# A change to a kernel

A Trainium2 kernel in raw Bass. Each change is traced through the code before it is run; then its result is given, and at the end why.

## The inputs

From the reference program:

~~~python
D_MODEL = 1024
BATCH = 1
SEQ = 512
DEPTH = 1
CHUNK = 64
Q_BLOCK = 128
NORM_EPS = 1e-6
MLA_HEADS = 8
MLA_Q_RANK = 384
MLA_KV_RANK = 256
MLA_NOPE = 64
MLA_ROPE = 32
MLA_QK_DIM = MLA_NOPE + MLA_ROPE
MLA_V = 64
ROPE_THETA = 10000.0
FOX_HEADS = 8
FOX_HEAD_DIM = 64
FOX_WIDTH = FOX_HEADS * FOX_HEAD_DIM
SSM_HEADS = 16
SSM_HEAD_DIM = 64
SSM_INNER = SSM_HEADS * SSM_HEAD_DIM
SSM_GROUPS = 2
SSM_STATE = 128
SSM_CONV = 4
SSM_XBC = SSM_INNER + 2 * SSM_GROUPS * SSM_STATE
D_FF = 2816
FFN_CONV = 3
N_BRANCH = 3
MLA_OUT = MLA_HEADS * MLA_V
MLA_IN = MLA_Q_RANK + MLA_KV_RANK + MLA_ROPE
FOX_IN = 3 * FOX_WIDTH + FOX_HEADS
SSM_IN = SSM_INNER + SSM_XBC + SSM_HEADS
GATE_IN = N_BRANCH * D_MODEL
D_IN = MLA_IN + FOX_IN + SSM_IN + GATE_IN
PLE_DIM = 256
BRANCH_WIDTH = D_MODEL // 2
N_BRANCH_2 = 4
SG_BLOCK = 128
SG_GROUPS = 4
SG_WIDTH = BRANCH_WIDTH
GLA_HEADS = 4
GLA_DK = 64
GLA_DV = BRANCH_WIDTH // GLA_HEADS
GLA_RANK = 16
GLA_TAU = 16.0
ATT_HEADS = 8
ATT_BAND = 9
def setup_inputs(seed=0):
    out = dict(first_inputs(seed))
    for name, value in second_inputs(seed + 1).items():
        if name != "x":
            out[name + "_2"] = value
    return out
def setup_inputs(seed=0):
    import zlib
    import numpy as np
    out = dict(_drawn_inputs(seed))
    spreads = {}
    factors = {'norm_mix_g': 3.041,
     'b_gate': 8.0,
     'mla_q_norm_g': 8.0,
     'mla_kv_norm_g': 8.0,
     'mla_q_gain': 8.0,
     'mla_k_gain': 8.0,
     'fox_q_gain': 8.0,
     'fox_k_gain': 8.0,
     'ssm_conv_b': 22.78,
     'ssm_D': 180.979,
     'ssm_norm_g': 20.242,
     'norm_ffn_g': 3.566,
     'ffn_conv_b': 7.219,
     'sg_ln_g_2': 42.073,
     'sg_ln_b_2': 172.765,
     'gla_b_a_2': 5.881,
     'gla_norm_g_2': 37.459,
     'conv_dw_b_2': 19.132,
     'conv_ln_g_2': 145.233,
     'conv_ln_b_2': 200.0,
     'b_gate_2': 29.6,
     'norm3_g_2': 200.0,
     'b_ple_gate_2': 200.0,
     'norm1_g_2': 2.783,
     'sg_b_2': 29.363,
     'gla_w_a2_2': 3.502,
     'att_rel_bias_2': 24.466,
     'norm2_g_2': 8.0,
     'p_2': 8.0,
     'w_ple_gate_2': 8.0,
     'w_ple_2': 8.0}
    for name, (base, spread) in spreads.items():
        noise = np.random.default_rng([zlib.crc32(name.encode()), seed]).standard_normal(out[name].shape)
        drawn = base * np.exp(spread * noise) if base else spread * noise
        out[name] = __import__('jax').numpy.asarray(drawn.astype(out[name].dtype))
    for name, factor in factors.items():
        out[name] = (out[name] * factor).astype(out[name].dtype)
    return out
~~~

## The kernel

This version passes the check below. Parts that the changes do not touch are left out, as marked.

~~~python
from contextlib import ExitStack
import numpy as np
import concourse.bass as bass
from concourse import mybir
F32 = mybir.dt.float32
F32R = mybir.dt.float32r
I32 = mybir.dt.int32
ALU = mybir.AluOpType
ACT = mybir.ActivationFunctionType
AX = mybir.AxisListType.X
P = 128
EPS = 1e-6
# ... lines 13 to 16 left out
def build(nc, A, out):
    S, DM = A["x"].shape[1:]
    NT = S // P
# ... lines 20 to 25 left out
    SH = A["ssm_D"].shape[1]
# ... lines 27 to 39 left out
        for cc in range(2):
# ... lines 41 to 45 left out
    SCAN_GATES = [[x] for x in order[2:11]]
# ... lines 47 to 50 left out
    with ExitStack() as ctx:
        def sb(name, shape, dt=F32):
            return ctx.enter_context(nc.sbuf_tensor(name, shape, dt))
        def sem(name):
            return ctx.enter_context(nc.semaphore(name))
# ... lines 56 to 78 left out
        ident = sb("ident", [P, P])
        ones = sb("ones", [P, P])
        with ExitStack() as again:
            mask_r = again.enter_context(nc.sbuf_tensor("mask_r", [P, S], F32R))
# ... lines 83 to 97 left out
        drow = sb("drow", [P, SH])
        pick = sb("pick", [P, SH])
        unit = sb("unit", [P, 1], F32R)
        ps = [ctx.enter_context(nc.psum_tensor(f"ps{i}", [P, 512], F32)) for i in range(NB)]
        def split_at(off, *shape):
            return at(off, *shape, area=arena_r)
# ... lines 104 to 106 left out
        def split_rows(tag, n):
            if tag == "G1":
                if n < 2:
                    return split_beside(0, 4, S), split_beside(4 * S, 4, S)
                return split_at(16384, KT, S), split_at(20480, KT, S)
            return split_at(8192 + 2048 * (n % 2), 4, S), split_at(12288 + 2048 * (n % 2), 4, S)
        def whole_row(tag, n, k):
            if tag == "G1" and n == 2:
                return at(12288, NT, KT, P)[:, :, k, :]
            return at(2048 * n + k * S, S).rearrange("p (t i) -> p t i", t=NT)
        def gate_places(tag):
            if tag == "G1":
                return at(0, 1, 4, S), at(4096, KT, S), split_at(8192, KT, S), split_at(12288, KT, S)
            return at(20480, 2, 4, S), at(16384, KT, S), split_at(0, KT, S), split_at(4096, KT, S)
# ... lines 121 to 129 left out
        def plain(ap):
            return ap.bitcast(F32)
# ... lines 132 to 139 left out
        def bc(ap, shape):
            return ap.to_broadcast(shape)
# ... lines 142 to 176 left out
        diagonals_ready = sem("diagonals_ready")
# ... lines 178 to 196 left out
        act_ready = sem("act_ready")
        y_split = sem("y_split")
        sum_ready = sem("sum_ready")
        prod_ready = sem("prod_ready")
        merged_ready = sem("merged_ready")
        sgu_out = sem("sgu_out")
        conf_out = sem("conf_out")
        x_ready = sem("x_ready")
        h_ready = sem("h_ready")
        ssm_rows = sem("ssm_rows")
        ssm_exp = sem("ssm_exp")
        decay_ready = sem("decay_ready")
        mix_ready = sem("mix_ready")
        xdt_ready = sem("xdt_ready")
        yc_ready = sem("yc_ready")
        yn_ready = sem("yn_ready")
        rel_in = sem("rel_in")
        rel_tab = sem("rel_tab")
        rel_out = sem("rel_out")
        rel_tiles = sem("rel_tiles")
        load_in = sem("load_in")
        pool_zero = sem("pool_zero")
        gate_bias_ready = sem("gate_bias_ready")
        decay_sums_ready = sem("decay_sums_ready")
        decay_exps_ready = sem("decay_exps_ready")
        decayed_keys_ready = sem("decayed_keys_ready")
        gla_out_ready = sem("gla_out_ready")
        sgu_values_ready = sem("sgu_values_ready")
        sgu_weights_ready = sem("sgu_weights_ready")
        conv_centred = sem("conv_centred")
        conv_squared = sem("conv_squared")
        conv_added = sem("conv_added")
        conv_scaled = sem("conv_scaled")
        conv_root_ready = sem("conv_root_ready")
        xw_ready = sem("xw_ready")
        xd_ready = sem("xd_ready")
        ssm_rs = sem("ssm_rs")
        ple_gates_ready = sem("ple_gates_ready")
        rel_dram = nc.dram_tensor("rel_dram", [HEADS, 640], F32, kind="Internal").ap()
        col = {}
        place = []
        def param(name, ap, n):
            start = place[-1][1] + place[-1][2] if place else 0
            if start // P != (start + n - 1) // P:
# ... lines 241 to 299 left out
        slabs = []
        release = []
        stage_slabs = []
        XN, JUNK = 16384, 20480
        TAPS = A["conv_dw_w_2"].shape[1]
        FIRST_TAPS = 8
        TAP_ORDER = [(j, c) for cs in ((0, 1), (2, 3)) for j in range(FIRST_TAPS) for c in cs]
        TAP_ORDER += [(j, c) for j in range(FIRST_TAPS, TAPS) for c in range(4)]
        TAPS_SLAB, LAST_TAPS = 10, 10
        BIAS = 14336
        GLU, CONV = 23040, 6144
        first_params = [p for p in place if p[1] < P]
        slab_of = {}
        def use(eng, name):
            eng.wait_ge(pe_done, DONE[name])
            return ps[HOME[name][0]]
        def freed(ins, name):
            ins.then_inc(bank_free[HOME[name][0]], 1)
        def taken(eng, name):
# ... lines 319 to 324 stand in the diff
        @block.tensor
        def _(pe):
            parts = [0]
            def bank(name, counted=True, pinned=None, hold=False):
                if pinned is None:
                    pinned = ring.pop(0)
                    if not hold:
                        ring.append(pinned)
                HOME[name] = (pinned, uses[pinned])
                if counted:
                    DONE[name] = len(DONE) + 1
                slab_of[name] = len(slabs) - 1
                if uses[pinned]:
                    pe.wait_ge(bank_free[pinned], uses[pinned])
                uses[pinned] += 1
                return ps[pinned]
            ring, uses = list(range(NB)), [0] * NB
            def slab(kt, cols, *pieces):
                i = len(slabs)
# ... lines 344 to 353 left out
            def gemm_f(name, w, kt, c0, tiles, src, n0=0, between=None):
                for c in range(tiles):
                    b = bank((name, n0 + c))
                    for k in range(kt):
                        sl = slice(c0 + c * P, c0 + (c + 1) * P)
# ... lines 359 to 413 left out
            def gemm_f_by_halves(name, w, tiles, between=None):
                banks = [bank((name, c), counted=False) for c in range(tiles)]
                for half in range(2):
# ... lines 417 to 420 left out
                    cols = slice(half * S // 2, (half + 1) * S // 2)
# ... lines 422 to 429 left out
            def pair(off, tiles):
                return split_at(off, tiles, S), split_at(off + tiles * S, tiles, S)
# ... lines 432 to 436 left out
            def norm_half(half):
                tag, n, _ = norm_now
                pe.wait_ge(xn_ready, NT * n + 2 * half + 2)
                for i in range(KT // 2):
                    b = bank((tag, half, i))
                    for k in (2 * i, 2 * i + 1):
                        for t in range(2):
                            tr = pe.transpose(b[:, (k % 2) * 2 * P + t * P:(k % 2) * 2 * P + (t + 1) * P],
                                              at(XN, NT, DM)[:, 2 * half + t, k * P:(k + 1) * P], ident[:, :])
                    tr.then_inc(pe_done, 1)
            def attention(tags, first, lhs, rhs, v, p, pts, ready, beside_scores=None):
                ring[:] = [b for b in ring if b != PAIR_BANK]
                steps = len(tags) * STEPS
                def turns(step):
                    tag, j, pair, t = step_of(tags, step)
                    for r in (2 * j, 2 * j + 1):
# ... lines 453 to 455 left out
                        for kb in range(t + 1):
                            tr = pe.transpose(b[:, (c + kb) * P:(c + kb + 1) * P],
                                              weights(p, r)[:, kb * P:(kb + 1) * P], ident[:, :])
# ... lines 459 to 508 left out
            def turn_head(tag, which, h, src, d):
                b = bank((tag, which, h))
                for t in range(NT):
                    tr = pe.transpose(b[0:d, t * P:(t + 1) * P], src[:, t, h, 0:d], ident[:, :])
# ... lines 513 to 517 left out
            def pe_init():
                pe.wait_ge(consts, 1)
                pe.wait_ge(gain_in, 16)
                pe.transpose(bank("gain")[:, 0:KT], rows[0:KT, 0, :], ident[0:KT, 0:KT]).then_inc(pe_done, 1)
            def pe_mla():
                def first_parameters():
                    pe.wait_ge(first_params_in, 16 * (len(first_params) - 1))
                    pe.transpose(bank(("par", 0))[:, 0:P], rows[:, 0, :], ident[:, :]).then_inc(pe_done, 1)
                for i in range(2):
# ... lines 527 to 532 left out
                    if i == 0:
                        pe.wait_ge(params_in, 16 * (len(place) - len(first_params)))
                        for j in range(1, NPAR):
                            b = bank(("par", j))
                            pe.transpose(b[:, 0:P], rows[:, j, :], ident[:, :]).then_inc(pe_done, 1)
# ... lines 538 to 544 left out
                for t in range(NT):
                    tr = pe.transpose(b[:, t * ROPE:(t + 1) * ROPE], at(1024, S)[0:ROPE, t * P:(t + 1) * P],
                                      ident[0:ROPE, 0:ROPE])
# ... lines 548 to 551 left out
                for j, k in enumerate((0, 3)):
                    for t in range(NT):
                        mm = pe.matmul(b[:, 4 * j + t:4 * j + t + 1], sq[:, k, t * P:(t + 1) * P],
                                       ones[:, 0:1], start=True, stop=True)
# ... lines 556 to 574 left out
                for t in range(NT):
                    tr = pe.transpose(b[:, t * HEADS:(t + 1) * HEADS], Fc[0:HEADS, t * P:(t + 1) * P],
                                      ident[0:HEADS, 0:HEADS])
# ... lines 578 to 599 left out
            def pe_ssm():
                acc = at(21512, 3, S)
                full = A["w_in"][0].rearrange("(k p) n -> p k n", p=P)
                def turn_conv(c):
# ... lines 604 to 606 left out
                    for t in range(NT):
                        tr = pe.transpose(b[:, t * P:(t + 1) * P], src[:, t * P:(t + 1) * P], ident[:, :])
# ... lines 609 to 614 left out
                for t in range(NT):
                    tr = pe.transpose(b[:, t * P:(t + 1) * P], SS[:, t * P:(t + 1) * P], ident[:, :])
                tr.then_inc(pe_done, 1)
                b = bank("cdec")
                for t in range(NT):
                    mm = pe.matmul(b[:, t * SH:(t + 1) * SH], EB[0:SH, t, :], ident[0:SH, 0:SH],
# ... lines 621 to 630 left out
                for x in PRE_GATES:
                    gate_slab("G1", *x)
                BC, Bt = at(16384, 4, S), at(18432, NT, 256)
                xdt, xw, St, M = at(20480, DM), at(21504, DM), at(22528, DM), at(23552, 2, 4, P)
                pe.wait_ge(act_ready, 12)
                def yturn(t):
                    for half in range(2):
                        b = bank(("yT", t, half))
                        pe.wait_ge(yn_ready, t + 1)
                        for k in range(4):
                            tr = pe.transpose(b[:, k * P:(k + 1) * P],
                                              at(12288, NT, DM)[:, t, (4 * half + k) * P:(4 * half + k + 1) * P],
                                              ident[:, :])
                        tr.then_inc(pe_done, 1)
                for t in range(NT):
                    tok = slice(t * P, (t + 1) * P)
                    b = bank(("cb", t))
                    for g in range(2):
                        mm = pe.matmul(b[:, g * P:(g + 1) * P], BC[:, g, tok], BC[:, 2 + g, tok],
# ... lines 650 to 660 stand in the diff
                        for g in range(2):
                            b = bank(("yo", t, g))
                            pe.matmul(b[:, :], BC[:, 2 + g, tok], St[:, g * 512:(g + 1) * 512],
                                      start=True, stop=True).then_inc(pe_done, 1)
                    if t < NT - 1:
                        for g in range(2):
                            b = bank(("up", t, g))
                            if g == 0:
                                pe.wait_ge(xw_ready, t + 1)
                            pe.matmul(b[:, :], Bt[:, t, g * P:(g + 1) * P], xw[:, g * 512:(g + 1) * 512],
                                      start=True, stop=True).then_inc(pe_done, 1)
                    arow(0)
                    for n, kind, cc, j in SCAN_GATES[2 * t]:
                        gate_slab("G1", n, kind, cc, j, lambda: arow(1))
                    pe.wait_ge(xdt_ready, t + 1)
                    for q in range(4):
                        if q % 2 == 0:
                            b = bank(("yd", t, q // 2))
                        pe.wait_ge(mix_ready, 4 * t + q + 1)
# ... lines 680 to 687 left out
                        if q == 1:
# ... lines 689 to 693 left out
                            for n, kind, cc, j in SCAN_GATES[2 * t + 1]:
                                gate_slab("G1", n, kind, cc, j, small_products)
                for n, kind, cc, j in SCAN_GATES[2 * NT]:
                    gate_slab("G1", n, kind, cc, j)
# ... lines 698 to 719 left out
            def branches(tag):
                if tag == "G1":
# ... lines 722 to 726 left out
            def pe_gates1():
                for n, kind, cc, j in REST_GATES:
                    gate_slab("G1", n, kind, cc, j)
# ... lines 730 to 763 left out
            def pe_band():
# ... lines 765 to 773 left out
                def part(h):
                    return slice(64 * (h % 2), 64 * (h % 2) + 64)
# ... lines 776 to 779 left out
            def pe_gla():
# ... lines 781 to 801 left out
                for c in range(2):
                    b = bank(("kd", c))
                    for t in range(NT):
                        tr = pe.transpose(b[:, t * P:(t + 1) * P], kd[:, c, t * P:(t + 1) * P], ident[:, :])
# ... lines 806 to 808 left out
                def updates(c0):
                    taken(pe, ("kd", 1))
                    taken(pe, ("gv", NT - 1, 0))
                    for c in range(c0, c0 + 4, 2):
                        two = [bank(("upd", c)), bank(("upd", c + 1))]
                        for pair in range(2):
                            for j in range(2):
                                rs = slice(64 * j, 64 * j + 64)
                                mm = pe.matmul(two[j][:, pair * 256:(pair + 1) * 256],
                                               kz[rs, c // 2, j, pair * P:(pair + 1) * P],
                                               v[rs, c // 2, pair * 256:(pair + 1) * 256], start=True, stop=True)
# ... lines 820 to 860 left out
                for t in range(NT):
                    pe.wait_ge(gla_out_ready, t + 1)
                    for k in range(4):
                        tr = pe.transpose(banks[k][:, t * P:(t + 1) * P], o[:, t, k * P:(k + 1) * P], ident[:, :])
                        if t == NT - 1:
                            tr.then_inc(pe_done, 1)
            def pe_sgu():
# ... lines 868 to 871 left out
                for g in range(4):
                    tr = pe.transpose(b[:, g * P:(g + 1) * P], sw[:, g, :], ident[:, :])
# ... lines 874 to 896 left out
            def column_sums(name, src, nth):
                b = bank(name)
                pe.wait_ge(conv_added, nth)
                pe.matmul(b[:, :], ones[:, :], src, start=True, stop=True).then_inc(pe_done, 1)
# ... lines 901 to 908 left out
            def pe_ple():
                pt, pin = pair(0, 2), at(7168, NT, 256)
                for half in range(2):
                    gemm_t_long("pg", A["w_ple_gate_2"][0].rearrange("(k p) n -> p k n", p=P), 512 * half, hnt, half,
                                between=(lambda t: norm_half(1) if t == 1 else None) if half == 0 else None)
                    if half == 0:
                        pe.wait_ge(load_in, 16 * 7)
                        for k in range(2):
                            b = bank(("pT", k))
                            for t in range(NT):
                                tr = pe.transpose(b[:, t * P:(t + 1) * P], pin[:, t, k * P:(k + 1) * P], ident[:, :])
# ... lines 920 to 946 left out
        def _(sp):
            def parameters():
# ... lines 949 to 959 left out
                sp.dma_start(hb[96:96 + SH, 1:2], A["ssm_dt_bias"].rearrange("l h -> h l"), allow_slow_non_contiguous=True).then_inc(small_in, 16)
                sp.dma_start(hb[0:SH, 2:3], A["ssm_A_log"].rearrange("l h -> h l"), allow_slow_non_contiguous=True).then_inc(small_in, 16)
# ... lines 962 to 994 left out
        def _(pool):
            chain = [0]
            def link(ins):
                chain[0] += 1
                ins.then_inc(pool_chain, 1)
                pool.wait_ge(pool_chain, chain[0])
# ... lines 1001 to 1010 left out
            def pool_init():
# ... lines 1012 to 1014 left out
                link(pool.memset(ident[:, :], 0.0))
                link(pool.affine_select(out=ident[:, :], in_=ident[:, :], compare_op=ALU.not_equal, fill=1.0,
                                        base=0, pattern=[[-1, P]], channel_multiplier=1))
                link(pool.memset(ones[:, :], 1.0))
                link(pool.affine_select(out=tri[:, :], in_=ones[:, :], compare_op=ALU.is_ge, fill=0.0,
                                        base=0, pattern=[[1, P]], channel_multiplier=-1))
                chunk_mask()
                pool.memset(hb[:, 6:7], EPS)
                for i in range(ROPE // 2):
                    last = pool.memset(invf[:, i:i + 1], float(np.float32(1.0) / np.float32(
                        np.float32(10000.0) ** (np.float32(2 * i) / np.float32(ROPE)))))
                last.then_inc(consts, 1)
            def pool_ssm():
                pool.memset(at(19456, S), 0.0).then_inc(pool_zero, 1)
                pool.memset(at(20480, 2, 516)[:, :, 0:3], 0.0).then_inc(pool_zero, 1)
                xt, xw = at(12288, NT, DM), at(21504, DM)
                TS = at(19968, NT, P)
                HQ = [P, SH, HD]
                def hv(ap):
                    return ap.rearrange("p (h d) -> p h d", d=HD)
                taken(pool, ("xtok", 9))
                taken(pool, "ss")
                pool.wait_ge(act_ready, 12)
# ... lines 1038 to 1052 stand in the diff
                        if t > 0:
                            use(pool, ("up", t - 1, 1))
                        pool.tensor_tensor(hv(xw), hv(x), bc(TS[:, t, 64:64 + SH].unsqueeze(2), HQ), ALU.mult)\
                            .then_inc(xw_ready, 1)
                    pool.wait_ge(xdt_ready, t + 1)
                    if t < NT - 1:
# ... lines 1059 to 1065 stand in the diff
                    pool.wait_ge(sums_inverted, first + step + 1)
                    s = 2 * (step % STEPS) + 1
                    pool.tensor_scalar(weights(p, s), weights(p, s), rowinv[:, s:s + 1], None, ALU.mult)\
                        .then_inc(odd_weights_ready, 1)
            def pool_ffn1():
                pool.memset(at(12288, 4, 516)[:, :, 0:2], 0.0).then_inc(pool_zero, 1)
            def pool_gla():
                pool.memset(at(16384, NT, 2, 256), 0.0).then_inc(pool_zero, 1)
                pool.memset(at(8192, 4, S), 0.0).then_inc(pool_zero, 1)
            def pool_norm1():
                pool.wait_ge(rel_tab, 1)
                pool.dma_start(rel_dram, at(512, 640)[0:HEADS, :]).then_inc(rel_out, 16)
                pool.wait_ge(rel_out, 16)
            def pool_convin():
                taken(pool, ("ai", NT - 1, 3))
                link(pool.memset(mask[:, :], 0.0))
                pool.memset(mask[64:P, S - 64:S], -NEG).then_inc(mask_ready, 1)
                pool.wait_ge(mask_ready, 3)
                bias = at(BIAS, HEADS, 512)
# ... lines 1085 to 1094 left out
        def _(act):
# ... lines 1096 to 1098 left out
            def split(upto):
                while made[0] < min(upto + 1, len(slabs)):
                    j = made[0]
                    n = slabs[j][0] * slabs[j][1]
                    act.wait_ge(slab_in[j % RING], 16 * loaded(j))
                    act.activation(WH[:, j % RING, 0:n], W[:, j % RING, 0:n], ACT.Copy).then_inc(slab_hi, 1)
                    made[0] += 1
            def split_piece(j, q):
                assert made[0] == j
                n = slabs[j][0] * slabs[j][1] // 4
                sl = slice(q * n, q * n + n)
# ... lines 1110 to 1119 left out
            def link(ins):
                chain[0] += 1
                ins.then_inc(act_chain, 1)
                act.wait_ge(act_chain, chain[0])
# ... lines 1124 to 1137 left out
            def act_norm(n, gain, tag=None):
                def evict(half):
                    cols = slice(half * S // 2, (half + 1) * S // 2)
# ... lines 1141 to 1162 left out
                act.activation(hb[:, 7:8], ones[:, 0:1], ACT.Sqrt)
# ... lines 1164 to 1195 left out
            def act_mla():
                cg, sq = split_at(2048, 5, S), at(15360, 5, S)
                taken(act, ("par", 0))
                for i in range(5):
# ... lines 1200 to 1203 left out
                    if i == 1:
                        split(slab_of["c", 2] + 1)
                        act.wait_ge(cos_arg, 1)
                        act.activation(hb[0:SH, 5:6], hb[0:SH, 2:3], ACT.Exp)
                        act.activation(cosin[:, :, :, :], cosin[:, :, :, :], ACT.Sin).then_inc(cos_done, 1)
                b = result(("c", 5))
                freed(act.activation(at(1024, S)[0:96 + SH, :], b[0:96 + SH, :], ACT.Copy), ("c", 5))
# ... lines 1211 to 1222 left out
                for half in range(2):
                    for t in range(NT):
                        b = result(("ukv", t, half))
                        bv = b[:, :].rearrange("p (h d) -> p h d", h=4)
                        hs = slice(4 * half, 4 * half + 4)
# ... lines 1228 to 1264 left out
                act.activation(at(6144, S)[0:SH, :], at(1024, S)[96:96 + SH, :], ACT.Identity, bias=hb[96:96 + SH, 1:2],
# ... lines 1266 to 1281 left out
            def act_ssm():
                SZ = at(8192, NT, DM)
                raw, acc, BC = at(20480, 2, 516), at(21512, 3, S), at(16384, 4, S)
                SS, w = at(19456, S), at(24576, S)[0:SH, :]
# ... lines 1286 to 1288 left out
                softplus(at(6144, S)[0:SH, :], at(6656, S)[0:SH, :])
                rows_high("G1", 0)
                act.wait_ge(ssm_rows, 1)
                for t in range(NT):
                    tok = slice(t * P, (t + 1) * P)
                    act.activation(w[:, tok], SS[0:SH, tok], ACT.Exp, scale=-1.0,
                                   bias=SS[0:SH, (t + 1) * P - 1:(t + 1) * P])
                act.activation(SS[96:96 + SH, :], SS[0:SH, :], ACT.Exp).then_inc(ssm_exp, 1)
# ... lines 1297 to 1313 left out
                for x in PRE_GATES:
                    gate_out("G1", *x)
                tmp, xt = at(24576, 2, 512), at(12288, NT, DM)
                def decay(i):
                    taken(act, ("ai", i // 4, i % 4))
                    act.activation(tmp[:, i % 2, :], tmp[:, i % 2, :], ACT.Exp).then_inc(decay_ready, 1)
                def sum_squares(t):
                    act.wait_ge(x_ready, t + 1)
                    act.activation(SZ[:, t, :], xt[:, t, :], ACT.Square, accum_out=stat[:, t:t + 1])\
                        .then_inc(ssq_ready, 1)
                    root(stat[:, t:t + 1])
                def scale(t):
                    act.wait_ge(ssm_rs, t + 1)
                    act.activation(xt[:, t, :], xt[:, t, :], ACT.Copy, scale=stat[:, t:t + 1]).then_inc(yn_ready, 1)
                for t in range(NT):
                    if t > 0:
                        sum_squares(t - 1)
                    decay(4 * t)
                    if t > 0:
                        scale(t - 1)
                    decay(4 * t + 1)
# ... lines 1335 to 1340 stand in the diff
                    if t == 2:
                        rows_high("G1", 1)
                sum_squares(NT - 1)
                scale(NT - 1)
                for n, kind, cc, j in SCAN_GATES[2 * NT]:
                    gate_out("G1", n, kind, cc, j)
            GATES = {"G1": ("b_gate", 0, 3), "G2": ("b_gate2", KT, 4)}
            def rows_high(tag, n):
                kt = 8 if (tag, n) == ("G1", 2) else 4
                before = n - 2 if tag == "G2" else 0 if (tag, n) == ("G1", 1) else -1
                if before >= 0:
                    result(((tag, "b", before, 1), 3))
                if (tag, n) == ("G1", 2):
                    taken(act, ("yT", NT - 1, 1))
                ys = split_rows(tag, n)[0]
                for k in range(kt):
                    act.activation(in_tiles(ys[:, k, :]), whole_row(tag, n, k), ACT.Copy).then_inc(hi_ready, 1)
            def gate_out(tag, n, kind, cc, j):
                bname, sums, count = GATES[tag]
# ... lines 1360 to 1362 left out
                if kind == "g":
                    if (tag, n, cc, j) == ("G1", 0, 0, 0):
# ... lines 1365 to 1372 left out
                cs = range(4) if (tag, n) != ("G1", 2) else (2 * j, 2 * j + 1)
# ... lines 1374 to 1379 left out
            def act_gates1():
                for n, kind, cc, j in REST_GATES:
                    if (n, kind, cc, j) == (2, "g", 0, 0):
                        rows_high("G1", 2)
                        taken(act, (("G1", "b", 1, 1), 3))
                        xr = A["x"][0].rearrange("(t p) d -> p t d", p=P)
                        act.dma_start(X[:, :, :], xr).then_inc(x_again, 16)
                    gate_out("G1", n, kind, cc, j)
# ... lines 1388 to 1396 left out
            def act_ffn1(i0, i1):
                raw, acc, p, hh = at(12288, 2, 2, 516), at(14352, 2, 2, S), at(16400, 2, S), split_at(0, i1 - i0, S)
# ... lines 1399 to 1433 left out
            def act_gla():
# ... lines 1435 to 1464 left out
                for c in range(2):
                    b = result(("gqk", c))
                    for j in range(2):
                        rs = slice(64 * j, 64 * j + 64)
                        ins = act.activation(qz[rs, 2 * c + j, :], b[rs, :], ACT.Copy, scale=64 ** -0.5)
# ... lines 1470 to 1527 left out
            def act_ff2(i0, i1):
                r, hh = at(16384, 3, S), split_at(0, 16, S)
# ... lines 1530 to 1540 left out
            def act_ple():
# ... lines 1542 to 1545 left out
                pt = split_at(0, 2, S)
# ... lines 1547 to 1577 left out
        def _(dve):
# ... lines 1579 to 1582 left out
            def split(upto):
                while made[0] < min(upto + 1, len(slabs)):
                    j = made[0]
                    n = slabs[j][0] * slabs[j][1]
                    dve.wait_ge(slab_hi, j + 1)
                    dve.tensor_tensor(WL[:, j % RING, 0:n], W[:, j % RING, 0:n], plain(WH[:, j % RING, 0:n]),
                                      ALU.subtract).then_inc(slab_lo, 1)
                    made[0] += 1
            pieces = [0]
            def split_piece(j, q, high_made=False):
                assert made[0] == j
                n = slabs[j][0] * slabs[j][1] // 4
                sl = slice(q * n, q * n + n)
# ... lines 1596 to 1600 left out
                ins = dve.tensor_tensor(WL[:, j % RING, sl], W[:, j % RING, sl], plain(WH[:, j % RING, sl]),
# ... lines 1602 to 1614 left out
            def low_of_product(dst, name, scale, hi):
                split(slab_of[name] + 1)
                high()
                freed(dve.scalar_tensor_tensor(dst, ps[HOME[name][0]][:, :], scale, plain(hi), ALU.mult,
                                               ALU.subtract), name)
            def link(ins):
                chain[0] += 1
                ins.then_inc(dve_chain, 1)
                dve.wait_ge(dve_chain, chain[0])
# ... lines 1624 to 1630 left out
            def dve_tables():
# ... lines 1632 to 1639 left out
                link(dve.tensor_tensor(angle[:, 0], bc(posf[:, :].unsqueeze(2), [P, NT, H2]),
                                       bc(invf[:, :].unsqueeze(1), [P, NT, H2]), ALU.mult))
# ... lines 1642 to 1667 left out
                dve.tensor_scalar(hb[0:SH, 4:5], hb[0:SH, 5:6], -1.0, None, ALU.mult).then_inc(par_ready, 1)
# ... lines 1669 to 1673 left out
            def dve_norm(n, gain, tag=None):
                def lows(half, k0=0, k1=KT):
                    cols = slice(half * S // 2, (half + 1) * S // 2)
                    for k in range(k0, k1):
# ... lines 1678 to 1681 left out
                        ins = dve.scalar_tensor_tensor(
                            HL[:, k, cols], ps[HOME[name][0]][:, k % 2 * 256:k % 2 * 256 + 256], pcol(gain, k),
                            plain(HH[:, k, cols]), ALU.mult, ALU.subtract)
# ... lines 1685 to 1766 left out
            def head_norm(T, sq, d, col0, nth):
# ... lines 1768 to 1773 left out
                link(dve.tensor_tensor(Tv, Tv, bc(st.unsqueeze(2), [P, 32, d]), ALU.mult))
            def rope(T, gain, tmp):
                H2 = ROPE // 2
                Tv = T.rearrange("p t h d -> p (t h) d")
                link(dve.tensor_tensor(Tv[:, :, NOPE:DQ], Tv[:, :, NOPE:DQ],
                                       bc(gain[:, :].unsqueeze(1), [P, 32, ROPE]), ALU.mult))
                x1, x2 = T[:, :, :, NOPE:NOPE + H2], T[:, :, :, NOPE + H2:DQ]
                c = bc(cosin[:, 0].unsqueeze(2), [P, NT, HEADS, H2])
                s = bc(cosin[:, 1].unsqueeze(2), [P, NT, HEADS, H2])
# ... lines 1783 to 1789 left out
            def dve_rel_table():
# ... lines 1791 to 1793 left out
                dve.tensor_copy(e8[:, 0:255], bc(r8[:, 319:320], [HEADS, 255]))
                dve.tensor_copy(e8[:, 255:575], r8[:, ::-1])
                dve.tensor_copy(e8[:, 575:640], bc(r8[:, 0:1], [HEADS, 65])).then_inc(rel_tab, 1)
            def dve_mla():
                Q, K = at(7168, NT, HEADS, DQ), at(10240, NT, HEADS, DQ)
                ch, cl = split_at(2048, 5, S), split_at(2048 + 5 * S, 5, S)
# ... lines 1800 to 1813 left out
                freed(dve.tensor_copy(K[:, :, :, NOPE:DQ],
                                     bc(b[:, 0:NT * ROPE].rearrange("p (t d) -> p t d", t=NT).unsqueeze(2),
# ... lines 1816 to 1848 left out
                dve.tensor_tensor_scan(a, bc(ones[0:HEADS, 0:1], [HEADS, S]), v, 0.0, ALU.mult, ALU.subtract)\
# ... lines 1850 to 1883 left out
            def fox_scale(T, col0):
# ... lines 1885 to 1888 left out
                dve.tensor_tensor(Tv, Tv, bc(st.unsqueeze(2), [P, 32, HD]), ALU.mult).then_inc(heads_ready, 1)
# ... lines 1890 to 1893 left out
            def dve_turn(tag, dst, d, gcol):
                for h in range(HEADS):
                    dve_turn_head(tag, h, dst, d, gcol)
            def dve_ssm():
                raw, acc = at(20480, 2, 516), at(21512, 3, S)
                xt, Bt = at(12288, NT, DM), at(18432, NT, 256)
                SS, EB = at(19456, S), at(25088, NT, P)
                v, a = at(6144, S)[0:SH, :], at(6656, S)[0:SH, :]
                w = at(24576, S)[0:SH, :]
                split(slab_of["z", 0, 1] - 1)
                rows_low("G1", 0)
                dve.wait_ge(soft_ready, 2)
                dve.wait_ge(pool_zero, 1)
                link(dve.scalar_tensor_tensor(v, v, 0.0, a, ALU.max, ALU.add))
                link(dve.tensor_copy(SS[32:32 + SH, :], v))
                link(dve.tensor_scalar(a, v, hb[0:SH, 4:5], None, ALU.mult))
                for t in range(NT):
                    tok = slice(t * P, (t + 1) * P)
                    ins = dve.tensor_tensor_scan(SS[0:SH, tok], bc(ones[0:SH, 0:1], [SH, P]), a[:, tok], 0.0,
# ... lines 1913 to 1925 stand in the diff
                dve.tensor_copy(SS[64:64 + SH, :], w).then_inc(ssm_rows, 1)
                last = dve.tensor_copy(EB[0:SH, :, :],
                                       bc(SS[96:96 + SH, :].rearrange("p (t l) -> p t l", t=NT)[:, :, P - 1:P],
                                          [SH, NT, P]))
                last.then_inc(ssm_rows, 1)
                split(slab_of["z", 0, 1])
                TS, CD = at(19968, NT, P), stat2[:, 0:NT * SH]
                split(slab_of["z", 0, 1] + 1)
                b = use(dve, "ss")
                freed(dve.tensor_copy(TS, b[:, :].rearrange("p (t f) -> p t f", t=NT)), "ss")
                b = use(dve, "cdec")
                freed(dve.tensor_copy(CD, b[:, 0:NT * SH]), "cdec")
                def take(c):
                    b = use(dve, ("xtok", c))
                    src = b[:, :].rearrange("p (t f) -> p t f", t=NT)
                    dst = xt[:, :, c * P:(c + 1) * P] if c < 8 else Bt[:, :, (c - 8) * P:(c - 7) * P]
                    freed(dve.tensor_copy(dst, src), ("xtok", c))
                for c in range(12):
                    copied(("xbc", c))
# ... lines 1945 to 1958 left out
                for x in PRE_GATES:
                    gate_sum("G1", *x)
# ... lines 1961 to 1969 left out
                HQ = [P, SH, HD]
# ... lines 1971 to 1980 left out
                def keep(t):
                    for half in range(2):
                        b = use(dve, ("yT", t, half))
                        freed(dve.tensor_tensor(xt[:, t, half * 512:(half + 1) * 512].rearrange("p (k i) -> p k i", k=4),
                                                b[:, :].rearrange("p (k i) -> p k i", k=4),
                                                bc(pcol("ssm_g", 4 * half, 4).unsqueeze(2), [P, 4, P]), ALU.mult),
                              ("yT", t, half))
                for t in range(NT):
# ... lines 1989 to 1991 left out
                    dve.tensor_tensor(hv(xdt), hv(x), bc(TS[:, t, 32:32 + SH].unsqueeze(2), HQ), ALU.mult)\
                        .then_inc(xdt_ready, 1)
                    b = use(dve, ("cb", t))
                    freed(dve.tensor_tensor(cbm, b[:, 0:2 * P].rearrange("p (g i) -> p g i", g=2),
                                           bc(tri[:, :].unsqueeze(1), [P, 2, P]), ALU.mult), ("cb", t))
                    if t > 0:
                        variance(t - 1)
                    def diff(q):
                        i = 4 * t + q
                        b = use(dve, ("ai", t, q))
                        for j in range(4):
                            sl = slice(j * P, (j + 1) * P)
                            ins = dve.tensor_scalar(tmp[:, i % 2, sl], b[:, sl], TS[:, t, 4 * q + j:4 * q + j + 1],
                                                    0.0, ALU.subtract, ALU.min)
                        freed(ins, ("ai", t, q))
                    def mix(q):
# ... lines 2008 to 2012 left out
                        dve.tensor_tensor(M[:, q % 2], tmp[:, i % 2, :].rearrange("p (h i) -> p h i", h=4),
                                          bc(cbm[:, q // 2:q // 2 + 1, :], [P, 4, P]), ALU.mult)\
# ... lines 2015 to 2020 left out
                    if t > 0:
                        for g in range(2):
                            hs = slice(8 * g, 8 * g + 8)
                            b = use(dve, ("yo", t, g))
                            freed(dve.tensor_tensor(hv(xsc[:, :]), hv(b[:, :]),
                                                   bc(TS[:, t, 96 + 8 * g:104 + 8 * g].unsqueeze(2), [P, 8, HD]),
                                                   ALU.mult), ("yo", t, g))
                            taken(dve, ("yo", t, g))
                            link(dve.tensor_tensor(x[:, g * 512:(g + 1) * 512], x[:, g * 512:(g + 1) * 512],
                                                   xsc[:, :], ALU.add))
                    if t < NT - 1:
                        for g in range(2):
                            sl = slice(g * 512, (g + 1) * 512)
                            b = use(dve, ("up", t, g))
                            if t > 0:
                                taken(dve, ("up", t - 1, g))
                                link(dve.tensor_tensor(hv(St[:, sl]), hv(St[:, sl]),
                                                       bc(CD[:, t * SH + 8 * g:t * SH + 8 * g + 8].unsqueeze(2),
                                                          [P, 8, HD]), ALU.mult))
                                ins = dve.tensor_tensor(St[:, sl], St[:, sl], b[:, :], ALU.add)
                            else:
                                ins = dve.tensor_copy(St[:, sl], b[:, :])
                            freed(ins, ("up", t, g))
                    mix(0)
                    diff(1)
                    mix(1)
                    for n, kind, cc, j in SCAN_GATES[2 * t]:
# ... lines 2048 to 2053 stand in the diff
                        sl = slice(half * 512, (half + 1) * 512)
                        b = use(dve, ("yd", t, half))
                        freed(dve.tensor_tensor(x[:, sl], x[:, sl], b[:, :], ALU.add), ("yd", t, half))
                    diagonal(0)
                    for n, kind, cc, j in SCAN_GATES[2 * t + 1]:
                        gate_sum("G1", n, kind, cc, j)
                    if t == 2:
                        rows_low("G1", 1)
                    if t > 0:
                        keep(t - 1)
                    if t == 0:
                        taken(dve, ("z", NT - 1, 1))
                    diagonal(1)
                    taken(dve, ("yd", t, 1))
                    dve.tensor_tensor(x, x, SZ[:, t, :], ALU.mult).then_inc(x_ready, 1)
                variance(NT - 1)
                reciprocal(NT - 1)
                for n, kind, cc, j in SCAN_GATES[2 * NT]:
                    gate_sum("G1", n, kind, cc, j)
                keep(NT - 1)
            GATES = {"G1": 3, "G2": 4}
            def rows_low(tag, n):
                kt = 8 if (tag, n) == ("G1", 2) else 4
                yh, yl = split_rows(tag, n)
                for k in range(kt):
                    high()
                    dve.tensor_tensor(in_tiles(yl[:, k, :]), whole_row(tag, n, k), in_tiles(plain(yh[:, k, :])),
                                      ALU.subtract).then_inc(y_split, 1)
            def gate_sum(tag, n, kind, cc, j):
# ... lines 2083 to 2087 left out
                def merged_low(k):
                    high()
                    dve.tensor_tensor(ml[:, k, :], MG[:, k, :], plain(mh[:, k, :]), ALU.subtract)\
                        .then_inc(merged_ready, 1)
                cs = range(4) if (tag, n) != ("G1", 2) else (2 * j, 2 * j + 1)
# ... lines 2093 to 2110 left out
            def dve_gates1():
                for n, kind, cc, j in REST_GATES:
                    if (n, kind, cc, j) == (2, "g", 0, 0):
                        rows_low("G1", 2)
                    gate_sum("G1", n, kind, cc, j)
# ... lines 2116 to 2121 left out
            def add(tag, t, half):
                b = result((tag, t, half))
                sl = slice(half * 512, (half + 1) * 512)
# ... lines 2125 to 2129 left out
            def dve_ffn1(i0, i1):
                raw, acc, p = at(12288, 2, 2, 516), at(14352, 2, 2, S), at(16400, 2, S)
                hh, hl = split_at(0, i1 - i0, S), split_at((i1 - i0) * S, i1 - i0, S)
                for i in range(i0, i1 + 2):
# ... lines 2134 to 2153 left out
                    if i - 2 >= i0:
                        high()
                        dve.tensor_tensor(hl[:, i - 2 - i0, :], p[:, i % 2, :], plain(hh[:, i - 2 - i0, :]),
# ... lines 2157 to 2169 left out
            def dve_gla():
# ... lines 2171 to 2177 left out
                for c in range(2):
                    for j in range(8):
                        sl = slice(64 * j, 64 * j + 64)
                        ins = dve.tensor_tensor_scan(cum[:, c, sl], bc(ones[:, 0:1], [P, 64]), la[:, c, sl], 0.0,
# ... lines 2182 to 2198 left out
                for c in range(2):
                    b = use(dve, ("kd", c))
                    bv = b[:, :].rearrange("p (t f) -> p t f", t=NT)
                    for j in range(2):
                        rs = slice(64 * j, 64 * j + 64)
                        ins = dve.tensor_copy(kz[rs, :, j, c * P:(c + 1) * P], bv[rs, :, :])
# ... lines 2205 to 2209 left out
                def updates(c0):
                    for c in range(c0, c0 + 4):
# ... lines 2212 to 2214 left out
                        for pair in range(2):
                            for j in range(2):
                                rs = slice(64 * j, 64 * j + 64)
                                u = b[rs, pair * 256 + j * P:pair * 256 + (j + 1) * P]
                                if c == 0:
                                    ins = dve.tensor_copy(st[rs, c, pair, :], u)
                                else:
                                    ins = dve.scalar_tensor_tensor(
                                        st[rs, c, pair, :], st[rs, c - 1, pair, :],
                                        stat2[rs, 8 + 8 * pair + c:9 + 8 * pair + c], u, ALU.mult, ALU.add)
                        freed(ins, ("upd", c))
                sq, o, r = at(10240, NT, 512), at(22528, NT, 512), at(12288, NT, 512)
                def head_norms(t):
# ... lines 2228 to 2232 left out
                    link(dve.tensor_tensor(ov, ov, bc(st.unsqueeze(2), [P, 4, P]), ALU.mult))
# ... lines 2234 to 2245 left out
            def dve_sgu():
# ... lines 2247 to 2267 left out
                link(dve.tensor_tensor(v, v, bc(g.unsqueeze(1), [P, NT, 512]), ALU.mult))
                dve.tensor_tensor(v, v, bc(bb.unsqueeze(1), [P, NT, 512]), ALU.add).then_inc(sgu_values_ready, 1)
# ... lines 2270 to 2272 left out
                for k in range(4):
                    b = use(dve, ("mx", k))
                    freed(dve.tensor_tensor(tmp.rearrange("p (t i) -> p t i", t=NT),
                                           b[:, :].rearrange("p (t i) -> p t i", t=NT),
                                           bc(sb_[:, k:k + 1, :], [P, NT, P]), ALU.add), ("mx", k))
# ... lines 2278 to 2325 left out
            def dve_conv_norm():
                y, rs = at(CONV, 4, S), at(11776, S)
                b = use(dve, "cvar")
                freed(dve.tensor_scalar(rs, b[:, :], 1.0 / 512, EPS, ALU.mult, ALU.add), "cvar")
                dve.wait_ge(conv_root_ready, 1)
                link(dve.reciprocal(rs, rs))
                for c in range(4):
                    dve.tensor_tensor(y[:, c, :], y[:, c, :], rs, ALU.mult).then_inc(conv_scaled, 1)
            def dve_ff2(i0, i1):
                r, p = at(16384, 3, S), at(17920, 2, S)
                hh, hl = split_at(0, 16, S), split_at(16 * S, 16, S)
                for n in range(2 * i0, 2 * i1):
# ... lines 2338 to 2345 left out
                    dve.tensor_tensor(hl[:, k, :], p[:, n % 2, :], plain(hh[:, k, :]), ALU.subtract)\
                        .then_inc(h_ready, 1)
            def dve_ple():
                bias, g, gs, tmp = at(2048, DM), at(4096, 2, 512), at(12288, 2, NT, 512), at(5120, 512)
                th, tl = split_at(0, 2, S), split_at(2 * S, 2, S)
# ... lines 2351 to 2363 left out
                for t in range(NT):
                    for half in range(2):
                        sl = slice(half * 512, half * 512 + 512)
# ... lines 2367 to 2407 left out
~~~

## The check

Each version is built for the chip and then run in the instruction-level simulator with its race detector on. The run must end, and the outputs must be finite and agree with the reference within bounds. A version can fail by a data race, a semaphore race, a deadlock, NaN or inf, wrong values, a read of memory that it has not written, or a refusal by the build. The simulator fills memory that was never written with NaN and refuses most reads of bytes that still belong to an earlier tile.

## Change 1, to the kernel above

~~~diff
--- before.py
+++ after.py
@@ -319,6 +319,9 @@
             eng.wait_ge(bank_free[HOME[name][0]], HOME[name][1] + 1)
         def loaded(i):
             return sum(len(slabs[j][2]) for j in range(i % RING, i + 1, RING))
+        def scan_slab(t):
+            n, kind, cc, j = SCAN_GATES[2 * t + 1][0]
+            return slab_of[("G1", kind, n, cc), 2 * j if kind == "g" else 0]
         NORMS = {0: 0, 1: 1, 2: 2, 3: 3, 4: 4, "final": 5}
         SSQ = {0: 0, "ssm": 4, 1: 8, 2: 12, 3: 16, 4: 20, "final": 24}
         block = ctx.enter_context(nc.Block())
@@ -650,11 +653,9 @@
                                        start=True, stop=True)
                     mm.then_inc(pe_done, 1)
                     def arow(q):
-                        i = 4 * t + q
-                        rs = slice(64 * (i % 2), 64 * (i % 2) + 48)
                         b = bank(("ai", t, q))
-                        pe.wait_ge(diagonals_ready, i + 1)
-                        pe.matmul(b[:, :], bc(unit[rs, 0:1], [48, P]), split_at(19456, S)[rs, :],
+                        pe.wait_ge(diagonals_ready, 4 * t + q + 1)
+                        pe.matmul(b[:, :], bc(unit[:, 0:1], [P, P]), split_at(19456, S),
                                   start=True, stop=True).then_inc(pe_done, 1)
                     if t > 0:
                         taken(pe, ("up", t - 1, 1))
@@ -1038,15 +1039,14 @@
                 pool.wait_ge(small_in, 16 * 7)
                 def diagonal(i):
                     t, q = divmod(i, 4)
-                    rs = slice(64 * (i % 2), 64 * (i % 2) + 48)
-                    if i >= 2:
-                        use(pool, ("ai", (i - 2) // 4, (i - 2) % 4))
+                    rs = slice(0, 48)
+                    if i >= 1:
+                        use(pool, ("ai", (i - 1) // 4, (i - 1) % 4))
                     pool.tensor_tensor(split_at(19456, 4, P)[rs], bc(plain(mask_r[rs, t * P:(t + 1) * P]).unsqueeze(1), [48, 4, P]),
                                        bc(pick[rs, 4 * q:4 * q + 4].unsqueeze(2), [48, 4, P]), ALU.mult)\
                         .then_inc(diagonals_ready, 1)
                     pool.wait_ge(diagonals_ready, i + 1)
                 diagonal(0)
-                diagonal(1)
                 for t in range(NT):
                     x = xt[:, t, :]
                     if t < NT - 1:
@@ -1059,7 +1059,7 @@
                         pool.wait_ge(xw_ready, t + 1)
                     pool.tensor_tensor(hv(x), hv(x), bc(drow[:, :].unsqueeze(2), HQ), ALU.mult).then_inc(xd_ready, 1)
                     pool.wait_ge(xd_ready, t + 1)
-                    for i in range(4 * t + 2, min(4 * t + 6, 4 * NT)):
+                    for i in range(4 * t + 1, min(4 * t + 5, 4 * NT)):
                         diagonal(i)
             def attention(first, steps, p):
                 for step in range(steps):
@@ -1335,6 +1335,7 @@
                     for n, kind, cc, j in SCAN_GATES[2 * t]:
                         gate_out("G1", n, kind, cc, j)
                     decay(4 * t + 2)
+                    split(scan_slab(t) + 2)
                     decay(4 * t + 3)
                     for n, kind, cc, j in SCAN_GATES[2 * t + 1]:
                         gate_out("G1", n, kind, cc, j)
@@ -1913,13 +1914,11 @@
                                                  ALU.mult, ALU.add)
                 ins.then_inc(ssm_rows, 1)
                 dve.wait_ge(ssm_rows, 1)
-                dve.tensor_copy(unit[:, :], ones[:, 0:1])
-                for r in (0, 64):
-                    dve.tensor_tensor(pick[r:r + 48, :], ident[r:r + 48, r:r + SH],
-                                      ident[r:r + 48, r + 32:r + 32 + SH], ALU.add)
+                link(dve.memset(unit[:, :], 0.0))
+                dve.tensor_copy(unit[0:48, :], ones[0:48, 0:1])
+                dve.tensor_tensor(pick[0:48, :], ident[0:48, 0:SH], ident[0:48, 32:32 + SH], ALU.add)
                 link(dve.tensor_copy(mask_r[0:48, :], SS[0:48, :]))
                 link(dve.tensor_tensor(mask_r[32:48, :], SS[0:SH, :], plain(mask_r[0:SH, :]), ALU.subtract))
-                dve.tensor_copy(mask_r[64:112, :], plain(mask_r[0:48, :]))
                 split(slab_of["z", 0, 1] - 1)
                 dve.wait_ge(ssm_exp, 1)
                 link(dve.tensor_tensor(w, w, v, ALU.mult))
@@ -2048,6 +2047,7 @@
                         gate_sum("G1", n, kind, cc, j)
                     diff(2)
                     mix(2)
+                    split(scan_slab(t) + 2)
                     diff(3)
                     mix(3)
                     def diagonal(half):
~~~

### Trace

1. The hunks in order.
 - A helper `scan_slab(t)` reads `slab_of` for the first gate of `SCAN_GATES[2 * t + 1]`.
 - PE `arow(q)` contracts over 128 rows of `unit` and `split_at(19456, S)` instead of 48 rows at base 0 or 64.
 - Pool `diagonal(i)` always writes rows 0:48 and waits for `("ai", i-1)`. Only `diagonal(0)` precedes the loop, and the inner range becomes 4t+1..4t+4.
 - ACT gets `split(scan_slab(t) + 2)` between `decay(4t+2)` and `decay(4t+3)`.
 - DVE zeroes `unit`, sets rows 0:48 to one, builds `pick` for rows 0:48 only, and drops `mask_r[64:112]`.
 - DVE gets `split(scan_slab(t) + 2)` between `mix(2)` and `diff(3)`.

2. The helper. PE is traced first and `bank` does `slab_of[name] = len(slabs) - 1`. Gate names appear in `result(((tag, "b", before, 1), 3))`, so the form is ((tag, kind, n, cc), tile). The helper builds `("G1", kind, n, cc), 2 * j` or tile 0, which is the same form. `SCAN_GATES` has nine entries from `order[2:11]`, and t=3 indexes entry 7, so it is in range.

3. Who writes rows 48..127 of the moving operand? `split_at` is `at` with `area=arena_r`. The offsets of the two areas interlock: `cg` 2048..4608, `cl` 4608..7168, then `Q = at(7168, ...)`. They read as one memory seen under two dtypes, though the declaration is left out. Then columns 19456..19967 are `SS`. Pool writes all 128 partitions with `pool.memset(at(19456, S), 0.0)`. DVE then writes rows 0:16, 32:48 and 64:80, and ACT writes 96:112. No byte is unwritten in the shared reading.

4. Are the leftover values finite, since 0 times inf is NaN? Rows 64:80 hold `w` times softplus values. Rows 96:112 hold `Exp` of a cumulative sum of negative terms (`hb[.., 4]` is minus an exp), at most 1. The other rows hold the memset zero. With `unit` zero there, each adds exactly 0.

5. Are those leftover writes ordered before PE's read? PE transposes all of `SS[:, t * P:(t + 1) * P]` for "ss", so it already needs those rows. Pool waits `taken(pool, "ss")` before `diagonal(0)`, and `arow(0)` waits `diagonals_ready >= 1`. Both the earlier read and the rewrite are ordered.

6. Sum correctness. `pick[0:48]` is `ident[0:48, 0:16] + ident[0:48, 32:48]`: row h and row 32+h select head h, and rows 16..31 are zero. `mask_r` row h holds the rounded value and row 32+h the remainder. The product over `unit` gives high plus low, as before. Rows 64:112 of `pick` and `mask_r` lose their writes, and the only printed reader, `diagonal`, now uses `rs = slice(0, 48)`. The two identity inputs both start at partition 0, which avoids the different-quadrant hazard in the Trainium skill's VectorE page.

7. `unit` ordering. The memset is inside `link`, so DVE waits for its completion before `tensor_copy(unit[0:48, :], ...)`. The copy has no increment of its own, but linked DVE work and the freeing of "ss" follow it before Pool passes `taken(pool, "ss")`. Is a DVE memset on an F32R destination legal? The passing code fills `unit` by a copy, and its printed memsets use plain views. The Trainium skill does not say that F32R is refused, so this stays a residual risk.

8. Single buffering of the diagonal. i=0: no wait, count 1. i=1: `use(pool, ("ai", 0, 0))`, write, count 2, and `arow(1)` waits 2. i=4: waits for ("ai", 0, 3). i=15: waits for ("ai", 3, 2), and `arow(3)` at t=3 waits 16. Each rewrite follows the previous matmul's completion, so no WAR race is left.

9. Does the later `diagonal(1)` close a cycle? At t=0 Pool first does xw (no `up` wait), then waits `xdt_ready >= 1`, does the `drow` product, and then i=1. DVE issues `xdt` at the top of its loop before `diff`. PE order is cb, up (needs xw), arow(0), then a gate slab containing arow(1). None of the producers printed waits for arow(1).

10. Middle trip t=1. i=4 was made at the end of Pool's t=0 trip, so arow(0) finds count 5. i=5 needs xw (after up(0,1)), `xdt_ready >= 2`, and ai(1,0). DVE reaches the second `xdt` after the t=0 tail, whose PE work is all earlier in PE order. At t=3, Pool skips xw, and `min(17, 16)` ends at i=15. No cycle appears.

11. The split calls. With s = `scan_slab(t)`, both engines convert up to s+2. ACT waits on `slab_in`, DVE on `slab_hi`. The load of s+2 needs slab s+2-RING consumed. With three slots that is s-1, which belongs to the earlier `SCAN_GATES[2 * t]` and precedes PE's xdt wait. With two slots it is s itself, which PE runs at `q == 1` after mix(1).

12. Could slab s then need mix(3) or decay(4t+3), behind the split? `mix_ready >= 4t+3` and 4t+4 belong to q=2 and q=3, after the q==1 block. An arow(3) inside `small_products` needs only Pool and ai(t,2), and ai(t,2) is freed by `diff(2)` ahead of the split. The body of `small_products`, the gate bank order and RING are left out, so a cycle by bank wrap is not excluded. ACT performs decay(4t+2) before its split, and DVE's `mix(2)` waits on ACT for just that. The two splits run in the same order, hi then lo, each slab once through `made[0]`, so later smaller splits are no-ops.

13. Weighing. The riskiest new access is PE's read of rows 48..127 at 19456, closed by the full-height `pool.memset(at(19456, S), 0.0)` and zero rows of `unit`. The single buffer is closed by `use(pool, ("ai", (i - 1) // 4, (i - 1) % 4))`. Remaining doubts are the F32R memset (a build refusal) and a deadlock through the deeper split. Neither follows from printed lines, so the forecast is a pass.

Verdict before the run: it passes the check (chance of passing: 62 in 100).

### Result

The version was refused by the build.

~~~text
AssertionError: memset: ap has dtype dt.float32r, which MEMSET cannot write (the compiler back end fails NEFF generation with NCC_IXCG864, an ISA check); memset a float32 bitcast of the access pattern instead, ap.bitcast(dt.float32), which fills it with the constant's float32 bits (a float32r matmul truncates the low 12 mantissa bits of whatever the tile holds)
  line 2405, in kernel: build(nc, aps, out)
  line 1578, in build: @block.vector
  line 2387, in _: program[s]()
  line 1917, in dve_ssm: link(dve.memset(unit[:, :], 0.0))
~~~

## Trying a fix

Step 7 left this as its residual risk. The message confirms it at line 1917: `dve.memset(unit[:, :], 0.0)` names a dt.float32r destination, which MEMSET cannot write. The zero fill must go through `plain`, a float32 bitcast; the other printed memsets show no F32R view.

~~~diff
--- before.py
+++ after.py
@@ -1915,5 +1915,5 @@
                 ins.then_inc(ssm_rows, 1)
                 dve.wait_ge(ssm_rows, 1)
-                link(dve.memset(unit[:, :], 0.0))
+                link(dve.memset(plain(unit[:, :]), 0.0))
                 dve.tensor_copy(unit[0:48, :], ones[0:48, 0:1])
                 dve.tensor_tensor(pick[0:48, :], ident[0:48, 0:SH], ident[0:48, 32:32 + SH], ALU.add)
~~~

The destination is now float32 over the same bytes. Zero has no low mantissa bits to lose, and the linked fill still precedes the copy of ones into rows 0:48. The build stopped early, so the deeper slab splits could still deadlock, and the full-height matmul still rests on finite, ordered rows 48 to 127. Those left-out parts are the main risk, though the printed order favours a pass. Chance of passing: 77 in 100.

The patched version read memory that it had not written, or went out of bounds.

~~~text
RuntimeError: Attempt to read data for sbuf tensor arena_r (id: 13) accessed memory that's potentially conflicting with
  - arena (line 53, 
~~~

### A second try, on top of the first

The first fault is gone: the build accepts the bitcast memset, and a fault it hid now shows. The message, cut after line 53, refuses a read of `arena_r` bytes that conflict with `arena`. `arow` now reads all 128 rows of `split_at(19456, S)`, while `diagonal` writes only rows 0:48 there through `arena_r`. Rows 48:128 last held `SS`, written through `arena` by Pool's memset and later copies; steps 3 and 4 wrongly took that as enough. The changed `arow` matmul operand set this off. A repair that keeps the full-height read must write the remaining rows through `arena_r` after the last `SS` reads and before `arow(0)`. Pool already stands behind `taken(pool, "ss")`, so one linked full-height zero before `diagonal(0)` serves; later diagonals leave rows 48:128 alone.

~~~diff
--- before.py
+++ after.py
@@ -1047,4 +1047,5 @@
                         .then_inc(diagonals_ready, 1)
                     pool.wait_ge(diagonals_ready, i + 1)
+                link(pool.memset(plain(split_at(19456, S)), 0.0))
                 diagonal(0)
                 for t in range(NT):
~~~

The linked memset gives every row of columns 19456 to 19967 to `arena_r`, as float32 zero bits, before `diagonal(0)` writes rows 0:48 and raises `diagonals_ready`. Columns from 19968, where `TS` starts, stay untouched. The passing version already overwrote rows 0:48 and 64:112 behind the same waits, so a new race is unlikely. The extra slab splits were perhaps never reached in full, and a deadlock there is the main remaining risk. Chance of passing: 80 in 100.

The patched version passed the check.

The run confirms that both patches together pass; it was not made on a chip. For the check, both faults are cured: the memset really hands the bytes to `arena_r`. By step 4 the sum was already the same, so the last patch serves the simulator's rule and does not change the values; its price is a linked write in Pool. Neither that write's full height nor each slab split is proven alone. "Steps 3 and 4" overstates: step 4 asked only for finite values. "Later copies" omits ACT's `Exp` into rows 96:112. That `at` means `arena` is a guess at left-out lines.

## Why change 1 failed

A MEMSET cannot write a float32r destination. The rule comes from the builder's message, and the order of instructions plays no part in it. Before the change the rule was never met, because `dve.tensor_copy(unit[:, :], ones[:, 0:1])` filled the tensor, and a copy may write F32R.

A second rule showed once the build went through. `arena` and `arena_r` are two tensors over common memory, and the simulator refuses most reads through one of bytes that still belong to the other. Values that are finite, ordered and multiplied by zero do not satisfy it. The cut message names no instruction; that the read is `arow`'s follows from the patch that passed. Before the change `arow` read 48 rows at base 0 or 64, the rows that `diagonal` had just written through `split_at`, so every byte it read belonged to `arena_r`.

The full-height zero, written through `plain(split_at(19456, S))`, supplies that for the wider read. It stands behind `taken(pool, "ss")`, so the transposes of `SS` have finished with the old rows.

On a chip. The build refuses this version, so no program exists and nothing reaches a chip.

The trace in hindsight. Step 7 reached the right line and asked the right question, "Is a DVE memset on an F32R destination legal?". It left the question open for want of a printed refusal, and step 13 forecast a pass. The absence of a rule was taken as leave.

The printed code gave a warning: the replaced line filled `unit` by a copy, and the printed memsets write `at(...)` views or tensors that no printed line declares F32R, none a `split_at` view. A new opcode on a new dtype needed a positive ground.

Step 3 asked who writes rows 48 to 127 and closed the question with "No byte is unwritten in the shared reading". The run shows that this was not enough. The rule that the simulator refuses most reads of bytes still belonging to an earlier tile is printed under the check, and the trace had to ask through which tensor the last write went. Step 13 called this read the riskiest and closed it by the same memset. The patched version writes those rows through `arena_r` before `diagonal(0)`.

To carry over. When a change replaces a copy into a float32r tensor by a memset, check that MEMSET can write that dtype; here a float32 bitcast of the same bytes was accepted. When a change widens a read of memory that two tensors share, check that each added byte was last written through the tensor that reads it, because this simulator refuses most other reads, even where the values would be right.
